# A change to a kernel

A Trainium2 kernel in raw Bass. Each change is traced through the code before it is run; then its result is given, and at the end why.

## The inputs

From the reference program:

~~~python
D_MODEL = 1024
BATCH = 1
SEQ = 512
DEPTH = 2
HEAD_DIM = 64
ROPE_THETA = 10000.0
NORM_EPS = 1e-6
BLOCK = 128
NEG_INF = -1e30
A_Q_HEADS = 8
A_KV_HEADS = 2
A_HALF_WINDOW = 128
B_GROUPS = ((128, 1), (512, 4), (2048, 16))
B_HEADS_PER_GROUP = 4
MOE_GROUPS = 4
EXPERTS_PER_GROUP = 8
N_EXPERTS = MOE_GROUPS * EXPERTS_PER_GROUP
EXPERT_TOP_K = 2
D_EXPERT = 256
MOE_CHUNK = 1024
A_Q_DIM = A_Q_HEADS * HEAD_DIM
A_KV_DIM = A_KV_HEADS * HEAD_DIM
B_DIM = B_HEADS_PER_GROUP * HEAD_DIM
IN_SPLITS = [A_Q_DIM, A_KV_DIM, A_KV_DIM] + [B_DIM] * (3 * len(B_GROUPS)) + [D_MODEL, D_MODEL]
D_IN = sum(IN_SPLITS)
IN_OFFSETS = [int(v) for v in np.cumsum(IN_SPLITS)[:-1]]
kernel_name = 'hybrid_gqa_dilated_hmoe_encoder'
_drawn_inputs = setup_inputs
def setup_inputs(seed: int = 0) -> dict:
    key = jax.random.key(seed)
    ks = jax.random.split(key, 16)
    f32 = jnp.float32
    nrm = lambda k, shape, scale: jax.random.normal(k, shape, f32) * scale
    return {
        'x': jax.random.normal(ks[0], (BATCH, SEQ, D_MODEL), f32),
        'attn_norm_g': 1.0 + nrm(ks[1], (DEPTH, D_MODEL), 0.01),
        'w_in': nrm(ks[2], (DEPTH, D_MODEL, D_IN), D_MODEL ** -0.5),
        'a_sink': nrm(ks[3], (DEPTH, A_Q_HEADS), 0.5),
        'w_branch_a': nrm(ks[4], (DEPTH, A_Q_DIM, D_MODEL), A_Q_DIM ** -0.5),
        'w_branch_b': nrm(ks[5], (DEPTH, B_DIM, D_MODEL), B_DIM ** -0.5),
        'w_out': nrm(ks[6], (DEPTH, D_MODEL, D_MODEL), D_MODEL ** -0.5),
        'ffn_norm_g': 1.0 + nrm(ks[7], (DEPTH, D_MODEL), 0.01),
        'w_router_group': nrm(ks[8], (DEPTH, D_MODEL, MOE_GROUPS), D_MODEL ** -0.5),
        'b_router_group': nrm(ks[9], (DEPTH, MOE_GROUPS), 0.01),
        'w_router_expert': nrm(ks[10], (DEPTH, D_MODEL, N_EXPERTS), D_MODEL ** -0.5),
        'b_router_expert': nrm(ks[11], (DEPTH, N_EXPERTS), 0.01),
        'w_exp_gate': nrm(ks[12], (DEPTH, N_EXPERTS, D_MODEL, D_EXPERT), D_MODEL ** -0.5),
        'w_exp_up': nrm(ks[13], (DEPTH, N_EXPERTS, D_MODEL, D_EXPERT), D_MODEL ** -0.5),
        'w_exp_down': nrm(ks[14], (DEPTH, N_EXPERTS, D_EXPERT, D_MODEL), D_EXPERT ** -0.5),
        'final_norm_g': 1.0 + nrm(ks[15], (D_MODEL,), 0.01),
    }
def setup_inputs(seed=0):
    import zlib
    import numpy as np
    out = dict(_drawn_inputs(seed))
    spreads = {}
    factors = {'attn_norm_g': 3.298,
     'a_sink': 64.0,
     'b_router_expert': 2.694,
     'final_norm_g': 32.805,
     'b_router_group': 6.032}
    for name, (base, spread) in spreads.items():
        noise = np.random.default_rng([zlib.crc32(name.encode()), seed]).standard_normal(out[name].shape)
        drawn = base * np.exp(spread * noise) if base else spread * noise
        out[name] = __import__('jax').numpy.asarray(drawn.astype(out[name].dtype))
    for name, factor in factors.items():
        out[name] = (out[name] * factor).astype(out[name].dtype)
    return out
~~~

## The kernel

This version passes the check below. Parts that the changes do not touch are left out, as marked.

~~~python
import math
from contextlib import ExitStack
import concourse.bass as bass
from concourse import mybir
FP32 = mybir.dt.float32
F32R = mybir.dt.float32r
BF16 = mybir.dt.bfloat16
I32 = mybir.dt.int32
U32 = mybir.dt.uint32
ALU = mybir.AluOpType
ACT = mybir.ActivationFunctionType
AX = mybir.AxisListType
P = 128
T = 512
TT = T // P
D = 1024
KD = D // P
DH = 64
EPS = 1e-6
SCALE = DH ** -0.5
NE = 32
NGRP = 4
EPG = NE // NGRP
FE = 256
CAP = 64
PAIRS = NE // 2
NEVER = 1000.0
TURN = 16
NLOG = NGRP + NE
RING = 3
PARTS = {2: 4, 3: 4, PAIRS - 3: 2, PAIRS - 2: 4, PAIRS - 1: 4}
WHOLE = [n for n in range(2, PAIRS) if n not in PARTS]
MORE_AT = {s: sum(1 for n in WHOLE if n % RING == s) for s in range(RING)}
PARAMS = KD * NLOG + NLOG + 2 * KD + 8
V, R = "v", "rope"
BLOCK_A = [(V, 0), (R, 4), (R, 0), (R, 1), (R, 2), (R, 3)]
BLOCK_B = [(V, 0), (V, 1), (V, 2), (R, 0), (R, 1), (R, 2), (R, 3), (R, 4), (R, 5)]
BLOCK_C = BLOCK_B[3:] + BLOCK_B[:3]
BLOCKS = [BLOCK_A, BLOCK_B, BLOCK_C]
QKV = [(b, kind, idx) for b, blk in enumerate(BLOCKS) for kind, idx in blk]
NQ = len(QKV)
NGATE = 3 * KD
NOUT = 8
NT = NQ + NGATE + NOUT
ROPES = [sum(1 for q in QKV[:i] if q[1] == R) for i in range(NQ + 1)]
VS = [sum(1 for q in QKV[:i] if q[1] == V) for i in range(NQ + 1)]
SWAPS = [(ROPES[NQ] + 1) // 2, ROPES[NQ] // 2]
BLOCK_AT = [0, len(BLOCK_A), len(BLOCK_A) + len(BLOCK_B)]
NSTEP_A, NSTEP_B = 16, 4
STEPS = NSTEP_A + 2 * NSTEP_B
NEEDS = {0: 0, NSTEP_A: 1, NSTEP_A + NSTEP_B: 2}
FILLED = (*range(12), 13, 14, 16, 18)
NB = 2 * NSTEP_B
CHUNKS = [(0, 1), (1, 2), (2, 3), (3, 0)]
def score_bank(u, h):
    if u < NSTEP_A:
        return (2, 0, 1, 3)[2 * (u % 2) + h]
    return (2 * (u - NSTEP_A) + h + 2) % 3
def attention_order():
    order, turned = [], [0]
    for i in range(BLOCK_AT[1] + 1):
        order.append(("tile", i))
        if i == 1:
            order.append(("turn", 0))
    order += [("scores", 0), ("scores", 1), ("scores", 2)]
    waiting, nxt = [BLOCK_AT[1]], BLOCK_AT[1] + 1
    order += [("turn", waiting.pop()), ("tile", nxt)]
    if QKV[nxt][1] == V:
        waiting.append(nxt)
    nxt += 1
    def next_tile():
        nonlocal nxt
        last = nxt
        if nxt < NQ:
            order.append(("tile", nxt))
            nxt += 1
        if waiting:
            order.append(("turn", waiting.pop(0)))
        if last < NQ and QKV[last][1] == V:
            waiting.append(last)
    for u in range(STEPS):
        order.append(("transpose", u))
        if u in FILLED:
            next_tile()
        elif waiting:
            order.append(("turn", waiting.pop(0)))
        if u == STEPS - 5:
            order.append(("split", NQ))
        if u == STEPS - 4:
            order.append(("split", NQ + 1))
        if u == STEPS - 3:
            order += [("gate", 0), ("lse", 0)]
        if u == STEPS - 2:
            order.append(("split", NQ + 2))
        if u:
            order.append(("values", u - 1))
        if u + 3 < STEPS:
            order.append(("scores", u + 3))
    order += [("mix", 0), ("mix", 1), ("join", 0), ("values", STEPS - 1), ("join", 1), ("gate", 1)]
    assert nxt == NQ and not waiting
    return order
ORDER = attention_order()
K_ORDER = [6, 7, 0, 1, 2, 3, 4, 5]
OUT_SLOT = [0, 1, 0, 1, 2, 3, 0, 1]
HALVES = [(0, 0), (1, 0), (0, 1), (1, 1), (2, 0), (3, 0), (2, 1), (3, 1)]
NH = len(HALVES)
C_COS, C_SIN, C_ID, C_TRI, C_ONE, C_IOTA = 0, 512, 1024, 1152, 1280, 1408
C_TOK = C_IOTA + CAP + TURN
C_THR = C_TOK + 8
C_END = C_THR + 8
MA, MB, MG = 3 * P, 4 * P, 2 * P
def hybrid_encoder(nc, x_in, stream, gu_w, dn_w, params, g_rows, consts, masks, out):
    L = stream.shape[0]
    y_rows = nc.dram_tensor("y_rows", (2 * T, D), FP32, kind="Internal").ap()
    h2_rows = nc.dram_tensor("h2_rows", (T, D), FP32, kind="Internal").ap()
    def at(name, offset, shape, dt):
        return nc.alloc_sbuf_tensor_at(name, [P, *shape], dt, offset=offset)
    def after(n):
        return -(-n // 32) * 32
    KB = 1024
    base = after(nc.sbuf_base)
    R_X, R_C, R_W, R_H, R_Q, R_S = (base + n * KB for n in (0, 16, 31, 79, 135, 183))
    x = at("x", R_X, [TT, D], FP32)
    cst = at("cst", R_C, [C_END], FP32)
    o = R_C + 4 * C_END
    mask_a = at("mask_a", o, [MA], BF16); o = after(o + 2 * MA)
    mask_b = at("mask_b", o, [3, MG], BF16); o = after(o + 2 * 3 * MG)
    mask_b12 = at("mask_b12", o, [2 * P], BF16); o = after(o + 4 * P)
    par = at("par", o, [PARAMS], FP32); o = after(o + 4 * PARAMS)
    wr = par[:, 0:KD * NLOG].rearrange("p (k n) -> p k n", n=NLOG)
    br = par[:, KD * NLOG:KD * NLOG + NLOG]
    g_col = par[:, KD * NLOG + NLOG:KD * NLOG + NLOG + KD]
    g2_col = par[:, KD * NLOG + NLOG + KD:KD * NLOG + NLOG + 2 * KD]
    sink = par[:, PARAMS - 8:PARAMS]
    nsink = at("nsink", o, [8], FP32); o = after(o + 32)
    info = at("info", o, [TT, NE, 2], F32R); o = after(o + 4 * TT * 2 * NE)
# ... lines 137 to 143 left out
    dn = [at(f"dn{i}", r + 32 * KB, [2, 2, D], FP32) for i, r in enumerate((R_W, R_H, R_Q))]
    h_hi = at("h_hi", R_H, [KD, T], F32R)
    h_lo = at("h_lo", R_H + 16 * KB, [KD, T], F32R)
    o_hi = at("o_hi", R_H + 32 * KB, [6, T], F32R)
    o_lo = at("o_lo", R_H + 44 * KB, [6, T], F32R)
# ... lines 149 to 169 left out
    W_AT = (R_S + 8 * KB, R_S + 16 * KB, R_Q + 32 * KB, R_Q + 40 * KB)
# ... lines 171 to 183 left out
    def c(a, n):
        return cst[:, a:a + n]
    ident = c(C_ID, P)
    _w = [0]
    def word(n, *shape):
        a = _w[0]
        _w[0] += n
        v = rt[:, a:a + n]
        if len(shape) == 2:
            v = v.rearrange("p (a b) -> p a b", b=shape[1])
        if len(shape) == 3:
            v = v.rearrange("p (a b c) -> p a b c", b=shape[1], c=shape[2])
        return v
# ... lines 197 to 208 left out
    rounds_i = at("rounds_i", R_C + 15 * KB - 64, [2 * 4], I32)
    ss, ms, rs = small[:, 0:4], small[:, 4:8], small[:, 8:12]
    nt1, nt2 = small[:, 12:16], small[:, 16:20]
    nmx, den, es = small[:, 20:24], small[:, 24:28], small[:, 28:32]
    nm2 = small[:, 32:36]
    rsum = small[:, 36:40]
    cnt_s = small[:, 56:64]
    spare = small[:, 64:65]
    ms_a, ss_a = small[:, 68:72], small[:, 72:76]
    swap, keep, w_first, w_second = (small[:, 96 + 4 * n:100 + 4 * n] for n in range(4))
# ... lines 219 to 225 left out
    with ctx:
        bank = [ctx.enter_context(nc.psum_tensor(f"bank{i}", [P, T], FP32)) for i in range(8)]
        def sem(name):
            return ctx.enter_context(nc.semaphore(name))
        def sems(*names):
            return [sem(n) for n in names]
# ... lines 232 to 237 left out
        hhi_ok, hlo_ok = sems("hhi_ok", "hlo_ok")
# ... lines 239 to 265 left out
        MASK_PARTS = ((ysc[0], 0, MA), (ysc[1], MA, MA + 2 * MG), (ov_sc, MA + 2 * MG, MA + 4 * MG))
        def need(eng, s, value):
            eng.wait_ge(s, value + ahead[s])
        held = sem("held")
        block = ctx.enter_context(nc.Block())
        def width(u):
            t = u % TT
            return (min(TT, t + 2) - max(0, t - 1)) * P if u < NSTEP_A else MB
        def by_residue(ap):
            return ap.rearrange("p (a c r) -> p r c a", c=4, r=4)
        def chunk(ap, k):
            if k:
                return ap[:, k * P - 64:(k + 1) * P - 64]
            return ap.rearrange("p (b n) -> p b n", n=64)[:, 0:8:7, :]
        def in_order(ap):
            return ap.rearrange("p (r c a) -> p r c a", r=4, c=4)
        def hold(eng, s, value):
            eng.wait_ge(s, value)
            eng.sem_inc(held, 1)
        def overflow(eng, l, body):
            hold(eng, route_ok, l + 1)
            extra = eng.value_load(rounds_i[0:1, bass.ds(2 * l, 1)], min_val=0, max_val=7)
            before = eng.value_load(rounds_i[0:1, bass.ds(2 * l + 1, 1)], min_val=0, max_val=7 * PAIRS * 2)
            with eng.If(extra > 0):
                with eng.Fori(0, extra) as r:
                    with eng.Fori(0, PAIRS) as p:
                        body(r, p, before + r * PAIRS + p)
        @block.sync
        def _(sp):
            for t in range(TT):
                sp.dma_start(x[:, t, :], x_in[t * P:(t + 1) * P, :]).then_inc(x_ld[t], 16)
            def load_tile(l, i):
                if i >= 2:
                    need(sp, hi_ok, l * NT + i - 1)
                    need(sp, lo_ok, l * NT + i - 1)
                else:
                    need(sp, hi_ok, l * NT)
                    need(sp, lo_ok, l * NT)
                sp.dma_start(raw[:, i % 2, :], stream[bass.ds(l, 1), i, :, :].rearrange("o p n -> p (o n)")).then_inc(raw_ld[i % 2], 16)
            def load_gu(l, p):
                s = p % RING
                sp.dma_start(gu[s][:, :, :, :].rearrange("p e k n -> p e (k n)"),
                             gu_w[bass.ds(l * PAIRS + p, 1), :, :, :].rearrange("o e p n -> p (o e) n")).then_inc(gu_ld[s], 16)
            def load_dn(l, p):
                s = p % RING
                sp.dma_start(dn[s][:, :, :, :].rearrange("p e k n -> p e (k n)"),
                             dn_w[bass.ds(l * PAIRS + p, 1), :, :, :].rearrange("o e p n -> p (o e) n")).then_inc(dn_ld[s], 16)
            def load_gu_part(l, p, q):
                w = KD // PARTS[p]
                sp.dma_start(gu[p % RING][:, :, q * w:(q + 1) * w, :].rearrange("p e k n -> p e (k n)"),
                             gu_w[bass.ds(l * PAIRS + p, 1), :, :, q * w * 2 * FE:(q + 1) * w * 2 * FE].rearrange(
                                 "o e p n -> p (o e) n")).then_inc(gu_part[p][q], 16)
            def load_dn_part(l, p, f):
                sp.dma_start(dn[p % RING][:, :, f, :],
                             dn_w[bass.ds(l * PAIRS + p, 1), :, :, f * D:(f + 1) * D].rearrange("o e p n -> p (o e) n")).then_inc(dn_part[p][f], 16)
            def load_piece(l, p, n):
                if n < 8:
                    e, k = divmod(n, 4)
                    dst, src = gu[p][:, e, 2 * k:2 * k + 2, :].rearrange("p k n -> p (k n)"), gu_w[bass.ds(l * PAIRS + p, 1), e, :, k * D:(k + 1) * D]
                    done = first_gu[p]
                else:
                    e, f = divmod(n - 8, 2)
                    dst, src = dn[p][:, e, f, :], dn_w[bass.ds(l * PAIRS + p, 1), e, :, f * D:(f + 1) * D]
                    done = first_dn[p]
                sp.dma_start(dst, src.rearrange("o p n -> p (o n)")).then_inc(done, 16)
            def swap_halves(l, i):
                if QKV[i][1] == V:
                    return
                r = ROPES[i]
                sp.wait_ge(pj_act, l * NQ + i + 1)
                if r >= 2:
                    sp.wait_ge(rope_ok, l * ROPES[NQ] + r - 1)
                for q in range(4):
                    sp.dma_start(swp[q * 32:q * 32 + 32, r % 2, :], pj[(q ^ 1) * 32:(q ^ 1) * 32 + 32, r % 2, :]).then_inc(sw_ld[r % 2], 16)
            for l in range(L):
                for i in range(NT):
                    if 4 <= i < NQ + 2:
                        swap_halves(l, i - 4)
                    if i == NQ + 2:
                        swap_halves(l, NQ - 2)
                        swap_halves(l, NQ - 1)
                    if i == 2 and l:
                        sp.wait_ge(yl_ld[1][TT - 1], l * 16)
                    if i >= 2 or l == 0:
                        load_tile(l, i)
                    if i == 1 and l == 0:
                        sp.dma_start(par[:, :], params[0, :, :]).then_inc(par_ld, 16)
                    if i == NQ + 3:
# ... lines 354 to 391 left out
                def more_experts(r, p, q):
                    sp.wait_ge(dn_ok, (l + 1) * PAIRS)
                    need(sp, ov_sc, q * 16)
                    sp.dma_start(gu[0][:, :, :, :].rearrange("p e k n -> p e (k n)"),
                                 gu_w[bass.ds(l * PAIRS + p, 1), :, :, :].rearrange("o e p n -> p (o e) n")).then_inc(ov_ld, 16)
                    sp.dma_start(dn[0][:, :, :, :].rearrange("p e k n -> p e (k n)"),
                                 dn_w[bass.ds(l * PAIRS + p, 1), :, :, :].rearrange("o e p n -> p (o e) n")).then_inc(ov_ld, 16)
# ... lines 399 to 401 left out
                def load_rows(k):
                    for t in range(TT):
                        sp.dma_start(yld[:, k, t, :], y_rows[k * T + t * P:k * T + (t + 1) * P, :]).then_inc(yl_ld[k][t], 16)
# ... lines 405 to 423 left out
            sp.wait_ge(out_st, 5 * 16)
        def tile_bank(i):
            return 6 + i % 2 if i < BLOCK_AT[1] else 6
        BANK_BEFORE = {i: max(j for j in range(i) if tile_bank(j) == tile_bank(i)) for i in range(2, NQ)}
        @block.tensor
        def _(pe):
            mm = nc.tensor.matmul
            def three(dst, a, b, start, stop):
                (ah, al), (bh, bl) = a, b
                mm(dst, ah, bh, start=start, stop=False)
                mm(dst, ah, bl, start=False, stop=False)
                return mm(dst, al, bh, start=False, stop=stop)
            def wt(i, k, n=P, s=None):
                s = i % 2 if s is None else s
                return w_hi[s][:, k * n:(k + 1) * n], w_lo[s][:, k * n:(k + 1) * n]
            def project(dst, i, k0=0, src=(h_hi, h_lo), kn=KD):
                for k in range(kn):
                    last = three(dst, wt(i, k0 + k), (src[0][:, k, :], src[1][:, k, :]), k == 0, k == kn - 1)
                return last
            def keep_busy(dst, times):
                for _ in range(times):
                    mm(dst, ident, c(C_COS, dst.shape[-1]), start=True, stop=True)
            pe.sem_inc(pv_ok, ahead[pv_ok])
            pe.wait_ge(cst_ld, 16)
            for l in range(L):
                for n in range(TT - 2):
                    pe.wait_ge(x_ok, l * TT + n + 1)
                    keep_busy(bank[7][:, :], 2)
                for t in range(TT):
                    pe.wait_ge(xn_ok[t], l + 1)
                    for k in range(KD):
                        last = nc.tensor.transpose(bank[k][:, t * P:(t + 1) * P], xn[:, t, k * P:(k + 1) * P], ident)
                    last.then_inc(xt_ok, 1)
                def qkv_tile(i, l=l):
                    need(pe, lo_ok, l * NT + i + 1)
                    if i >= 2:
                        before = BANK_BEFORE[i] + 1
                        pe.wait_ge(pj_act, l * NQ + before)
                    if i == 0:
                        for n, k in enumerate(K_ORDER):
                            pe.wait_ge(hlo_ok, l * KD + n + 1)
                            last = three(bank[tile_bank(i)][:, :], wt(i, k), (h_hi[:, k, :], h_lo[:, k, :]), n == 0, n == KD - 1)
                    else:
                        last = project(bank[tile_bank(i)][:, :], i)
                    last.then_inc(w_used, 1)
                def transpose_v(i, l=l):
                    n = VS[i]
                    pe.wait_ge(pj_act, l * NQ + i + 1)
                    if n:
                        pe.wait_ge(v_ok, l * VS[NQ] + n)
                    before = [w for w in ORDER[:ORDER.index(("turn", i))] if w[0] == "transpose"]
                    if before:
                        pe.wait_ge(pta_ok, l * STEPS + len(before))
                        pe.wait_ge(ptd_ok, l * NSTEP_A + min(len(before), NSTEP_A))
                    for t in range(TT):
                        last = nc.tensor.transpose(bank[5][:, t * P:(t + 1) * P], vt[:, n % 2, t * P:(t + 1) * P], ident)
                    last.then_inc(vt_ok, 1)
                def scores(u, l=l):
                    if u < NSTEP_A and u % TT == 0:
                        pe.wait_ge(rope_ok, l * ROPES[NQ] + 2 + u // TT)
                    elif u in NEEDS:
                        end = BLOCK_AT[NEEDS[u]] + len(BLOCKS[NEEDS[u]])
                        pe.wait_ge(rope_ok, l * ROPES[NQ] + ROPES[end])
                    need(pe, mx_ok, l * STEPS + max(0, u - 1))
                    if u < NSTEP_A:
                        j, t = divmod(u, TT)
                        k0, k1 = max(0, t - 1), min(TT, t + 2)
                        for h in range(2):
                            rows = slice(h * DH, (h + 1) * DH)
                            last = mm(bank[score_bank(u, h)][:, 0:(k1 - k0) * P], qk_a[rows, j, t * P:(t + 1) * P],
                                      qk_a[rows, 4, k0 * P:k1 * P], start=True, stop=True)
                    else:
                        pair, r = divmod(u - NSTEP_A, TT)
                        qk = qk_b[pair]
                        cols = slice(r * P, (r + 1) * P)
                        if u > NSTEP_A:
                            pe.wait_ge(mh_ok, l * NB + u - NSTEP_A)
                        c0, c1 = CHUNKS[r]
                        for n in ([None] if c0 and c1 else [0, 1]):
                            for h in range(2):
                                rows = slice(h * DH, (h + 1) * DH)
                                dst = bank[score_bank(u, h)]
                                if n is None:
                                    mm(dst[:, 0:MG], qk[rows, 0, cols], qk[rows, 1, c0 * P - 64:(c1 + 1) * P - 64], start=True, stop=True)
                                else:
                                    mm(dst[:, n * P:(n + 1) * P], qk[rows, 0, cols], chunk(qk[rows, 1, :], CHUNKS[r][n]), start=True, stop=True)
                        for g in (1, 2):
                            for h in range(2):
                                rows = slice(h * DH, (h + 1) * DH)
                                last = mm(bank[score_bank(u, h)][:, (g + 1) * P:(g + 2) * P], qk[rows, 2 * g, cols],
                                          qk[rows, 2 * g + 1, cols], start=True, stop=True)
                    last.then_inc(sc_ok, 1)
                def transposes(u, l=l):
# ... lines 517 to 520 left out
                    for h in range(2):
                        if h:
                            pe.wait_ge(ptd_ok, l * NSTEP_A + min(u, NSTEP_A))
                            turned = sum(1 for what, i in ORDER[:ORDER.index(("transpose", u))] if what == "turn")
                            pe.wait_ge(v_ok, l * VS[NQ] + turned)
                        for k in range(width(u) // P):
                            last = nc.tensor.transpose(bank[4 + h][:, k * P:(k + 1) * P], prob[s][:, h, k * P:(k + 1) * P], ident)
                    last.then_inc(tr_ok, 1)
                def values(u, l=l):
# ... lines 530 to 533 left out
                    if u in NEEDS:
                        end = BLOCK_AT[NEEDS[u]] + len(BLOCKS[NEEDS[u]])
                        pe.wait_ge(v_ok, l * VS[NQ] + VS[end])
                    if t == 0 and 0 < pair < 5:
                        pe.wait_ge(ohi_ok, l * 6 + pair)
                        pe.wait_ge(olo_ok, l * 6 + pair)
                    if t == 0 and pair == 5:
                        pe.wait_ge(o12_ok, l * 2 + 1)
                        pe.wait_ge(od_ok, l * 2 + 1)
# ... lines 543 to 550 left out
                    for b, terms in parts_of:
                        for n, (v, c0) in enumerate(terms):
                            for h in range(2):
                                last = mm(bank[b][h * DH:(h + 1) * DH, cols], v[:, h * DH:(h + 1) * DH], pt[u % 2][:, h, c0:c0 + P],
                                          start=n == 0, stop=n == len(terms) - 1)
                    last.then_inc(pv_ok, 1)
                def mix(p, l=l):
                    if p == 0:
                        pe.wait_ge(lse_ok, l + 1)
                        pe.wait_ge(pj_act, (l + 1) * NQ)
                        need(pe, mx_ok, (l + 1) * STEPS)
                    dst = bank[6 if p == 0 else 2]
                    for kind in range(2):
                        for t in range(TT):
                            for h in range(2):
                                one = 4 * (p * NSTEP_B + t) + 2 * h + kind
                                half = dst[h * DH:(h + 1) * DH, :]
                                out = by_residue(half)[:, t, :, :] if kind else half[:, t * P:(t + 1) * P]
                                last = mm(out, lse_b[:, one:one + 1].to_broadcast([P, DH]), ident, start=kind == 0 and t == 0,
                                          stop=kind == 1 and t == TT - 1)
                    last.then_inc(dm_ok, 1)
                def first_gate(g, l=l):
                    if g == 0:
                        need(pe, mx_ok, (l + 1) * STEPS - 1)
                    need(pe, lo_ok, l * NT + NQ + g + 1)
                    project(bank[g][:, :], NQ + g).then_inc(w_used, 1)
                act_on = {"tile": qkv_tile, "turn": transpose_v, "scores": scores, "transpose": transposes, "values": values,
                          "gate": first_gate, "mix": mix}
                for what, i in ORDER:
                    if what in act_on:
                        act_on[what](i)
                def gates(it, half, l=l):
                    b4, i0 = 4 * (half % 2), NQ + 3 * half
                    need(pe, sig_ok, l * 2 * KD + it * 4 + 2 * half)
                    need(pe, br_ok, l * KD + it * 2 + half)
                    for gte in range(2):
                        need(pe, lo_ok, l * NT + it * 6 + i0 + gte + 1)
                        project(bank[b4 + gte][:, :], i0 + gte).then_inc(w_used, 1)
                def branch(it, half, l=l):
                    b4, i0 = 4 * half, NQ + 3 * half
                    need(pe, lo_ok, l * NT + it * 6 + i0 + 3)
                    project(bank[b4 + 2][:, :], i0 + 2, 0, (o_hi, o_lo), 4)
                    for k in range(2):
                        last = three(bank[b4 + 3][:, :], wt(i0 + 2, 4 + k), (o_hi[:, 4 + k, :], o_lo[:, 4 + k, :]), k == 0, k == 1)
                    last.then_inc(w_used, 1)
                pe.wait_ge(olo_ok, l * 6 + 6)
# ... lines 597 to 604 left out
                def out_step(dh, kp, t, l=l):
                    i = NQ + NGATE + dh * 4 + kp
                    for kk in range(2):
                        k = 2 * kp + kk
                        last = three(bank[4 * dh + t][:, :], (m_hi[:, t, k, :], m_lo[:, t, k, :]),
                                     wt(i, kk, 512, OUT_SLOT[dh * 4 + kp]), k == 0, k == KD - 1)
                    return last
# ... lines 612 to 619 left out
                def turn_x(n, l=l):
                    t, half = HALVES[n]
                    pe.wait_ge(xo_ok, l * 2 * TT + half * TT + t + 1)
                    if n >= 3:
                        pe.wait_ge(xtra_ok, l * NH + n - 2)
                    for j in range(4):
                        k = 4 * half + j
                        b, c0 = (1 + j // 2, j % 2) if n == NH - 1 else (n % 3, j)
                        last = nc.tensor.transpose(bank[b][:, c0 * P:(c0 + 1) * P], x[:, t, k * P:(k + 1) * P], ident)
                    last.then_inc(xtr_ok, 1)
                def router_logits(n, l=l):
# ... lines 631 to 641 left out
                    last.then_inc(lg_ok, 1)
                def count(dst, c0, tri, first, last):
                    return mm(dst, c(C_TRI if tri else C_ONE, P), c0, start=first, stop=last)
                need(pe, br_ok, l * KD + KD + 1)
                BETWEEN = {(0, 3): [("x", 0), ("x", 1)], (1, 3): [("l", 0), ("l", 1), ("x", 2), ("x", 3)],
                           (2, 1): [("l", 2), ("l", 3), ("x", 4), ("x", 5)], (2, 3): [("l", 4), ("l", 5)],
                           (3, 1): [("x", 6)], (3, 3): [("l", 6), ("x", 7), ("l", 7)]}
                for t in range(TT):
                    for kp in range(4):
# ... lines 651 to 662 left out
                        if (t, kp) == (3, 1):
                            pe.wait_ge(rk_ok, 2 * l + 1)
                            count(bank[5][:, 0:2 * NE], asg[:, 0:2, :], True, True, False)
                            count(bank[5][:, NE:2 * NE], asg[:, 0, :], False, False, True).then_inc(rank_ok, 1)
                            for b in range(2, 4):
                                for a in range(2):
# ... lines 669 to 671 left out
                count(bank[6][:, 3 * NE:4 * NE], asg[:, 2, :], False, False, False)
                count(bank[6][:, 2 * NE:4 * NE], asg[:, 2:4, :], True, False, True).then_inc(rank_ok, 1)
                for a in range(TT):
                    last = count(bank[5][:, 0:NE], asg[:, a, :], False, a == 0, a == TT - 1)
                last.then_inc(cnt_ok, 1)
                def read_info(s, src, e0, done):
                    for t in range(TT):
                        last = mm(bank[7][:, 0:4], sel[:, s, t, :], src[:, t, e0:e0 + 2, :].rearrange("p e n -> p (e n)"),
                                  start=t == 0, stop=t == TT - 1)
                    last.then_inc(done, 1)
                def turn(s, done):
                    for k in range(KD):
                        last = nc.tensor.transpose(bank[2 + k // 4][:, (k % 4) * P:(k % 4 + 1) * P], xg[s][:, k * P:(k + 1) * P], ident)
                    last.then_inc(done, 1)
                def up_step(b, x_s, w_s, k):
                    for e in range(2):
                        last = mm(bank[b][e * CAP:(e + 1) * CAP, :], xgt[:, x_s, k, e * CAP:(e + 1) * CAP], gu[w_s][:, e, k, :],
                                  start=k == 0, stop=k == KD - 1)
                    return last
                def up(b, x_s, w_s, done):
                    for k in range(KD):
                        last = up_step(b, x_s, w_s, k)
                    last.then_inc(done, 1)
                def turn_z(done):
                    for f in range(2):
                        last = nc.tensor.transpose(bank[6][:, f * P:(f + 1) * P], z[:, f * P:(f + 1) * P], ident)
                    last.then_inc(done, 1)
                def down_step(w_s, half, f):
                    for e in range(2):
                        last = mm(bank[4 + half][e * CAP:(e + 1) * CAP, :], zt[:, f, e * CAP:(e + 1) * CAP],
                                  dn[w_s][:, e, f, half * T:(half + 1) * T], start=f == 0, stop=f == 1)
                    return last
                def down(w_s, done):
                    for half in range(2):
                        for f in range(2):
                            last = down_step(w_s, half, f)
                    last.then_inc(done, 1)
                n0 = l * PAIRS
                def landed(first, later, n):
                    if n < 2:
                        pe.wait_ge(first[n], (l + 1) * (8 if first is first_gu else 4) * 16)
                    else:
                        nth = sum(1 for p in WHOLE if p < n and p % RING == n % RING)
                        pe.wait_ge(later[n % RING], (l * MORE_AT[n % RING] + nth + 1) * 16)
                def where(n):
                    pe.wait_ge(sel_ok, n0 + n + 1)
                    if n:
                        pe.wait_ge(ix_ok, n0 + n)
                    read_info(n % 2, info, 2 * n, inf_ok)
                def rows_in(n):
                    pe.wait_ge(xg_ld[n % 2], (l * (PAIRS // 2) + n // 2 + 1) * 16)
                    if n:
                        pe.wait_ge(xtd_ok, 2 * (n0 + n))
                    turn(n % 2, xgt_ok)
# ... lines 726 to 768 left out
                def more_experts(r, p, q):
# ... lines 770 to 773 left out
                    pe.wait_ge(ov_ga, (q + 1) * 16)
                    turn(0, ov_xt)
                    pe.wait_ge(ov_xe, 2 * (q + 1))
                    pe.wait_ge(ov_ld, (q + 1) * 32)
# ... lines 778 to 785 left out
        def _(act):
# ... lines 787 to 790 left out
            def split_hi(l, i, it=0):
                act.wait_ge(raw_ld[i % 2], (l * (NT // 2) + it * 3 + i // 2 + 1) * 16)
                if i >= 2:
                    act.wait_ge(w_used, l * NT + it * 6 + i - 1)
                run(w_hi[i % 2][:, :], raw[:, i % 2, :], ACT.Copy).then_inc(hi_ok, 1)
            def split_out_hi(l, n):
                i, s = NQ + NGATE + n, OUT_SLOT[n]
                act.wait_ge(raw_ld[i % 2], (l * (NT // 2) + i // 2 + 1) * 16)
                if s < 2:
                    act.wait_ge(w_used, l * NT + NQ + NGATE + max(m for m in range(n) if OUT_SLOT[m] == s) + 1)
                else:
                    need(act, mlo_ok, l * KD + KD + 1)
                run(w_hi[s][:, :], raw[:, i % 2, :], ACT.Copy).then_inc(hi_ok, 1)
            def square(t, l):
                act.wait_ge(x_ok, l * TT + t + 1)
                run(xn[:, t, :], x[:, t, :], ACT.Square, accum_out=ss[:, t:t + 1]).then_inc(sq_ok, 1)
            def root(t, n):
                act.wait_ge(ms_ok, n + 1)
                run(rs[:, t:t + 1], ms[:, t:t + 1], ACT.Sqrt).then_inc(rt_ok, 1)
            def scale_x(t, l):
                act.wait_ge(rs_ok, l * (TT - 1) + t + 1)
                run(xn[:, t, :], x[:, t, :], ACT.Identity, scale=rs[:, t:t + 1]).then_inc(xn_ok[t], 1)
            def norm(l):
                for t in range(TT - 1):
                    square(t, l)
                    if t == TT - 2 and l < L:
                        scale_x(0, l)
                    root(t, 2 * l * TT + t)
            def load_table():
                run(spare, ms[:, 0:1], ACT.Sqrt)
            act.wait_ge(warm_ok, 1)
            load_table()
            norm(0)
            for l in range(L):
# ... lines 825 to 833 left out
                for k in K_ORDER:
                    run(h_hi[:, k, :], bank[k][:, :], ACT.Identity, scale=g_col[:, k:k + 1]).then_inc(hhi_ok, 1)
                def epilogue(i, l=l):
                    _b, kind, idx = QKV[i]
                    act.wait_ge(w_used, l * NT + i + 1)
                    src = bank[tile_bank(i)]
                    if kind == V:
                        n = VS[i]
                        if n >= 2:
                            act.wait_ge(vt_ok, l * VS[NQ] + n - 1)
                        if _b and not idx:
                            run(vt[:, n % 2, 0:P].rearrange("p (b n) -> p b n", n=64), chunk(src, 0), ACT.Copy)
                            run(vt[:, n % 2, P:T], src[:, 64:T - 64], ACT.Copy).then_inc(pj_act, 1)
                        elif _b:
                            run(in_order(vt[:, n % 2, :]), by_residue(src[:, :]), ACT.Copy).then_inc(pj_act, 1)
                        else:
                            run(vt[:, n % 2, :], src[:, :], ACT.Copy).then_inc(pj_act, 1)
                        return
                    r = ROPES[i]
                    if r >= 2:
                        act.wait_ge(pj_dve, l * ROPES[NQ] + r - 1)
                        act.wait_ge(sw_ld[r % 2], (l * SWAPS[r % 2] + r // 2) * 64)
                    run(pj[:, r % 2, :], src[:, :], ACT.Copy).then_inc(pj_act, 1)
                def exps(u, l=l):
                    need(act, mx_ok, l * STEPS + u + 1)
                    s = u % 2
                    if u < NSTEP_A:
                        run(es[:, 2 * s:2 * s + 2], nm2[:, 2 * s:2 * s + 2], ACT.Exp)
                    for h in range(2):
                        if u < NSTEP_A:
                            p = prob[u % 3][:, h, 0:width(u)]
                            last = run(p, p, ACT.Exp, bias=nmx[:, 2 * s + h:2 * s + h + 1], scale=-1.0,
                                       accum_out=rsum[:, 2 * s + h:2 * s + h + 1])
                        else:
                            for kind in range(2):
                                p = prob[u % 3][:, h, kind * MG:(kind + 1) * MG]
                                one = 4 * (u - NSTEP_A) + 2 * h + kind
                                last = run(p, p, ACT.Exp, bias=max_b[:, one:one + 1], scale=-1.0, accum_out=sum_b[:, one:one + 1])
                    last.then_inc(ex_ok, 1)
                def copy_pt(u, l=l):
                    act.wait_ge(tr_ok, l * STEPS + u + 1)
                    need(act, pv_ok, l * STEPS + max(0, u - 1))
                    last = run(pt[u % 2][:, 0, 0:width(u)], bank[4][:, 0:width(u)], ACT.Copy)
                    if u >= NSTEP_A:
                        last = run(pt[u % 2][:, 1, :], bank[5][:, :], ACT.Copy)
                    last.then_inc(pta_ok, 1)
                def copy_o(pair, l=l):
                    need(act, pv_ok, l * STEPS + 4 * pair + 4)
                    if pair < 4:
                        run(o_hi[:, pair, :], bank[7][:, :], ACT.Copy).then_inc(ohi_ok, 1)
                    else:
                        run(by_residue(o_far[:, pair - 4, :]), in_order(bank[3][:, :]), ACT.Copy).then_inc(o12_ok, 1)
                def logs(l=l):
                    act.wait_ge(ex_ok, (l + 1) * STEPS)
                    run(lse_b, sum_b, ACT.Ln).then_inc(ln_ok, 1)
                    run(spare, ms[:, 0:1], ACT.Sigmoid)
                def near_weight(p, l=l):
                    act.wait_ge(dm_ok, l * 2 + p + 1)
                    run(w_near[:, p, :], bank[6 if p == 0 else 2][:, :], ACT.Sigmoid).then_inc(wn_ok, 1)
                def join(p, l=l):
                    act.wait_ge(of_ok, l * 2 + p + 1)
                    run(o_hi[:, 4 + p, :], o_near[:, p, :], ACT.Copy).then_inc(ohi_ok, 1)
                for what, i in ORDER:
                    if what == "tile":
                        if 0 < i < NQ - 1:
                            split_hi(l, i + 1)
                        epilogue(i)
                    elif what == "scores" and i < 2:
                        exps(i)
                    elif what == "transpose":
                        copy_pt(i)
                        if i + 2 < STEPS:
                            exps(i + 2)
                    elif what == "split":
                        split_hi(l, i)
                    elif what == "lse":
                        logs()
                    elif what == "mix":
                        near_weight(i)
                    elif what == "join":
                        join(i)
                    elif what == "values" and i % TT == TT - 1:
                        copy_o(i // TT)
                with act.Fori(0, KD // 2) as it:
                    for half in range(2):
                        i0 = NQ + 3 * half
                        for gte in range(2):
                            act.wait_ge(w_used, l * NT + it * 6 + i0 + gte + 1)
                            if gte == 0:
                                need(act, br_ok, l * KD + it * 2 + half)
                            run(sg[:, half, gte, :], bank[4 * half + gte][:, :], ACT.Sigmoid).then_inc(sig_ok, 1)
                        split_hi(l, i0 + 3, it)
                        split_hi(l, i0 + 4, it)
                        act.wait_ge(sum_ok, l * KD + it * 2 + half + 1)
                        run(m_hi[:, :, bass.ds(it * 2 + half, 1), :].rearrange("p t o n -> p t (o n)"),
                            mab[:, half, 0, :].rearrange("p (t n) -> p t n", n=P), ACT.Copy).then_inc(mhi_ok, 1)
                        split_hi(l, i0 + 5, it)
# ... lines 931 to 937 left out
                def copy_xtr(n, l=l):
                    act.wait_ge(xtr_ok, l * NH + n + 1)
                    if n < 2:
                        need(act, lo_ok, (l + 1) * NT)
                    else:
                        act.wait_ge(lg_ok, l * NH + n - 1)
                    if n == NH - 1:
                        run(xtr[:, n % 2, 0:2, :], bank[1][:, 0:2 * P].rearrange("p (k n) -> p k n", k=2), ACT.Copy).then_inc(xtra_ok, 1)
                    else:
                        run(xtr[:, n % 2, :, :], bank[n % 3][:, :].rearrange("p (k n) -> p k n", k=4), ACT.Copy).then_inc(xtra_ok, 1)
                def square_b(t, l=l):
                    act.wait_ge(xo_ok, l * 2 * TT + TT + t + 1)
                    if t >= 2:
                        act.wait_ge(h2_st[t % 2], (2 * l + 1) * 16)
                    run(xn2[t % 2][:, T:D], x[:, t, T:D], ACT.Square, accum_out=ss[:, t:t + 1]).then_inc(sq_ok, 1)
                def h2_tile(t, l=l):
                    act.wait_ge(rs2_ok, l * TT + t + 1)
                    run(xn2[t % 2][:, :], x[:, t, :], ACT.Identity, scale=rs[:, t:t + 1]).then_inc(h2_ok, 1)
# ... lines 956 to 980 left out
                def y_half(n):
                    act.wait_ge(dn_ok, n0 + n + 1)
                    need(act, ysc[n % 2], (l * (PAIRS // 2) + n // 2) * 16)
                    run(yb[n % 2][:, 0:T], bank[4][:, :], ACT.Copy).then_inc(ya_ok, 1)
# ... lines 985 to 990 left out
                def more_experts(r, p, q):
                    act.wait_ge(ov_gu, q + 1)
                    run(sil[:, :], bank[0][:, 0:FE], ACT.Silu).then_inc(ov_sil, 1)
# ... lines 994 to 1002 left out
        def _(dve):
            v = nc.vector
            tt, ts, stt = v.tensor_tensor, v.tensor_scalar, v.scalar_tensor_tensor
            def masks_in():
                for s, _a, _b in MASK_PARTS:
                    dve.wait_ge(s, ahead[s])
                v.tensor_copy(mask_a[:, :], mask_f32[:, 0:MA])
                v.tensor_copy(mask_b[:, :, :], mask_f32[:, MA:MA + 3 * MG].rearrange("p (r n) -> p r n", n=MG))
                v.tensor_copy(mask_b12[:, :], mask_f32[:, MA + 3 * MG:MA + 4 * MG])
            v.memset(ms[:, 0:1], 1.0).then_inc(warm_ok, 1)
            dve.wait_ge(cst_ld, 16)
            v.memset(rounds_i[0:1, :], 0)
# ... lines 1015 to 1020 left out
            def split_lo(l, i, it=0):
                need(dve, hi_ok, l * NT + it * 6 + i + 1)
                tt(w_lo[i % 2][:, :], raw[:, i % 2, :], w_hi[i % 2][:, :].bitcast(FP32), ALU.subtract).then_inc(lo_ok, 1)
            def mean(t, n):
                one = slice(t, t + 1)
                dve.wait_ge(sq_ok, n + 1)
                ts(ms[:, one], ss[:, one], 1.0 / D, EPS, ALU.mult, ALU.add).then_inc(ms_ok, 1)
            def rstd(one, n):
                dve.wait_ge(rt_ok, n + 1)
                v.reciprocal(nt1[:, one], rs[:, one])
                v.drain()
                for t in range(one.start, one.stop):
                    t = slice(t, t + 1)
                    stt(nt2[:, t], nt1[:, t], nt1[:, t], ms[:, t], ALU.mult, ALU.mult)
                v.drain()
                ts(nt2[:, one], nt2[:, one], -0.5, 1.5, ALU.mult, ALU.add)
                v.drain()
                return tt(rs[:, one], nt1[:, one], nt2[:, one], ALU.mult)
            def split_out_lo(l, n):
                i, s = NQ + NGATE + n, OUT_SLOT[n]
                need(dve, hi_ok, l * NT + i + 1)
                tt(w_lo[s][:, :], raw[:, i % 2, :], w_hi[s][:, :].bitcast(FP32), ALU.subtract).then_inc(lo_ok, 1)
            def scale_x(t):
                ts(xn[:, t, :], x[:, t, :], rs[:, t:t + 1], None, ALU.mult).then_inc(xn_ok[t], 1)
            def last_two(l):
                n = 2 * l * TT
                rstd(slice(TT - 2, TT - 1), n + TT - 2).then_inc(rs_ok, 1)
                scale_x(1)
                mean(TT - 1, n + TT - 1)
                rstd(slice(TT - 1, TT), n + TT - 1)
                v.drain()
                scale_x(TT - 1)
# ... lines 1053 to 1059 left out
            for l in range(L):
# ... lines 1061 to 1064 left out
                for n, k in enumerate(K_ORDER):
                    dve.wait_ge(hhi_ok, l * KD + n + 1)
                    stt(h_lo[:, k, :], bank[k][:, :], g_col[:, k:k + 1], h_hi[:, k, :].bitcast(FP32), ALU.mult,
                        ALU.subtract).then_inc(hlo_ok, 1)
# ... lines 1069 to 1071 left out
                def epilogue(i, l=l):
                    b, kind, idx = QKV[i]
                    if kind == V:
                        return
                    r = ROPES[i]
                    dve.wait_ge(pj_act, l * NQ + i + 1)
                    if r >= 2:
                        dve.wait_ge(rope_ok, l * ROPES[NQ] + r - 1)
                    tt(rca[:, r % 2, :], pj[:, r % 2, :], c(C_COS, T), ALU.mult).then_inc(pj_dve, 1)
                def copy_v(i, l=l):
                    b, kind, idx = QKV[i]
                    n = VS[i]
                    dve.wait_ge(vt_ok, l * VS[NQ] + n + 1)
                    dst = v_b[b - 1][:, idx, :, :] if b else v_a[:, :, :]
                    v.tensor_copy(dst, bank[5][:, :].rearrange("p (t n) -> p t n", t=TT)).then_inc(v_ok, 1)
                def maxima(u, l=l):
                    dve.wait_ge(sc_ok, l * STEPS + u + 1)
# ... lines 1089 to 1137 left out
                def copy_pt(u, l=l):
                    dve.wait_ge(tr_ok, l * STEPS + u + 1)
                    need(dve, pv_ok, l * STEPS + max(0, u - 1))
                    v.tensor_copy(pt[u % 2][:, 1, 0:width(u)], bank[5][:, 0:width(u)]).then_inc(ptd_ok, 1)
                def copy_o(pair, l=l):
                    if pair < 4:
                        dve.wait_ge(ohi_ok, l * 6 + pair + 1)
                        tt(o_lo[:, pair, :], bank[7][:, :], o_hi[:, pair, :].bitcast(FP32), ALU.subtract).then_inc(olo_ok, 1)
                    else:
                        dve.wait_ge(o12_ok, l * 2 + pair - 3)
                        tt(o_near[:, pair - 4, :], bank[7][:, :], o_far[:, pair - 4, :], ALU.subtract).then_inc(od_ok, 1)
                def lse(l=l):
                    dve.wait_ge(ln_ok, l + 1)
                    logs, tops = (a.rearrange("p (n k) -> p n k", k=2) for a in (lse_b, max_b))
                    tt(logs[:, :, 0], logs[:, :, 0], tops[:, :, 0], ALU.subtract)
                    tt(logs[:, :, 1], tops[:, :, 1], logs[:, :, 1], ALU.subtract).then_inc(lse_ok, 1)
                def join(p, l=l):
                    dve.wait_ge(wn_ok, l * 2 + p + 1)
                    o = o_near[:, p, :]
                    v.drain()
                    tt(o, o, w_near[:, p, :], ALU.mult)
                    v.drain()
                    tt(o, o, o_far[:, p, :], ALU.add).then_inc(of_ok, 1)
                    dve.wait_ge(ohi_ok, l * 6 + 4 + p + 1)
                    tt(o_lo[:, 4 + p, :], o, o_hi[:, 4 + p, :].bitcast(FP32), ALU.subtract).then_inc(olo_ok, 1)
# ... lines 1163 to 1202 left out
                def add_out(dh, t, l=l):
                    half = slice(dh * T, (dh + 1) * T)
                    tt(x[:, t, half], x[:, t, half], bank[4 * dh + t][:, :], ALU.add).then_inc(xo_ok, 1)
# ... lines 1206 to 1211 left out
                def norm_tile(t, l=l):
                    n = (2 * l + 1) * TT + t
                    one = slice(t, t + 1)
                    dve.wait_ge(sq_ok, n + 1)
                    stt(ms[:, one], ss[:, one], 1.0 / D, ms_a[:, one], ALU.mult, ALU.add).then_inc(ms_ok, 1)
                def scale_tile(t, l=l):
                    rstd(slice(t, t + 1), (2 * l + 1) * TT + t).then_inc(rs2_ok, 1)
                def rows(ap):
                    return ap.rearrange("p (o n) -> p o n", o=1)
# ... lines 1221 to 1269 left out
                def rank_group(g, l=l):
                    two = slice(2 * g, 2 * g + 2)
                    v.drain()
                    dve.wait_ge(rank_ok, 2 * l + g + 1)
                    tt(rankm[:, two, :], rankm[:, two, :],
                       bank[5 + g][:, 2 * g * NE:(2 * g + 2) * NE].rearrange("p (t n) -> p t n", n=NE), ALU.add)
                    v.drain()
# ... lines 1277 to 1293 left out
                def choose(s, e0, done, tiles=range(TT), first=0):
                    src = rankm[:, :, bass.ds(e0, 2)]
                    for t in tiles:
                        last = tt(sel[:, s, t, :].rearrange("p (e n) -> p e n", e=2),
                                  c(C_IOTA + first, CAP).rearrange("p (o n) -> p o n", o=1).to_broadcast([P, 2, CAP]),
                                  src[:, t, :].rearrange("p (e o) -> p e o", o=1).to_broadcast([P, 2, CAP]), ALU.is_equal)
                    if done is not None:
                        last.then_inc(done, 1)
                def slots(n, done):
                    for e in range(2):
                        half = slice(e * CAP, (e + 1) * CAP)
                        last = ts(slot[half, n, :], bank[7][half, 2 * e:2 * e + 2], float(2 * T), None, ALU.add)
                    last.then_inc(done, 1)
                def turned(s, done):
                    for kh in range(2):
                        k4 = slice(4 * kh, 4 * kh + 4)
                        tt(xgt[:, s, k4, :], bank[2 + kh][:, :].rearrange("p (k n) -> p k n", k=4),
                           g2_col[:, k4].rearrange("p (k o) -> p k o", o=1).to_broadcast([P, 4, P]), ALU.mult).then_inc(done, 1)
                def y_half(n):
                    dve.wait_ge(dn_ok, n0 + n + 1)
                    need(dve, ysc[n % 2], (l * (PAIRS // 2) + n // 2) * 16)
                    v.tensor_copy(yb[n % 2][:, T:D], bank[5][:, :]).then_inc(yd_ok, 1)
# ... lines 1316 to 1415 left out
            def final(t, half):
                return stt(yld[:, 1, t, half], x[:, t, half], rs[:, t:t + 1], g_row[:, half], ALU.mult, ALU.mult)
# ... lines 1418 to 1430 left out
        def _(pool):
            g = nc.gpsimd
            pool.sem_inc(mlo_ok, ahead[mlo_ok] + 1)
            for l in range(L):
# ... lines 1435 to 1469 left out
                def gather(n, done):
                    pool.indirect_dma_start(out=xg[n % 2][:, :], out_offset=None, in_=h2_rows[:, :],
                                            in_offset=bass.IndirectOffsetOnAxis(ap=slot[:, n, 1:2].bitcast(U32), axis=0),
                                            bounds_check=T - 1, oob_is_err=False).then_inc(done, 16)
                def scatter(n, done):
                    pool.indirect_dma_start(out=y_rows[:, :], out_offset=bass.IndirectOffsetOnAxis(ap=slot[:, n, 0:1].bitcast(U32), axis=0),
                                            in_=yb[n % 2][:, :], in_offset=None, bounds_check=2 * T - 1, oob_is_err=False).then_inc(done, 16)
                for s in range(2):
                    pool.wait_ge(h2_st[s], (l + 1) * 2 * 16)
# ... lines 1479 to 1491 left out
                def more_experts(r, p, q):
                    hold(pool, ov_ix, q + 1)
                    gather(0, ov_ga)
                    hold(pool, ov_y, q + 1)
                    scatter(0, ov_sc)
# ... lines 1497 to 1525 left out
    def tile(cols):
        return w_in[:, :, cols].reshape(L, KD, P, len(cols)).transpose(0, 2, 1, 3)
# ... lines 1528 to 1555 left out
    def up(a):
        return a[:, across].reshape(L, NE, KD, P, FE).transpose(0, 1, 3, 2, 4)
# ... lines 1558 to 1564 left out
    order = [h for j in range(4) for h in (j, j + 4)]
# ... lines 1566 to 1570 left out
def kernel(**inputs):
# ... lines 1572 to 1578 left out
    args = [nc.dram_tensor(f"in_{n}", arrays[n].shape, FP32, kind="ExternalInput").ap() for n in names]
    args.append(nc.dram_tensor("out_x", (T, D), FP32, kind="ExternalOutput").ap())
# ... lines 1581 to 1584 left out
~~~

## The check

Each version is built for the chip and then run in the instruction-level simulator with its race detector on. The run must end, and the outputs must be finite and agree with the reference within bounds. A version can fail by a data race, a semaphore race, a deadlock, NaN or inf, wrong values, a read of memory that it has not written, or a refusal by the build. The simulator fills memory that was never written with NaN and refuses most reads of bytes that still belong to an earlier tile.

## Change 1, to the kernel above

~~~diff
--- before.py
+++ after.py
@@ -35,7 +35,7 @@
 V, R = "v", "rope"
 BLOCK_A = [(V, 0), (R, 4), (R, 0), (R, 1), (R, 2), (R, 3)]
 BLOCK_B = [(V, 0), (V, 1), (V, 2), (R, 0), (R, 1), (R, 2), (R, 3), (R, 4), (R, 5)]
-BLOCK_C = BLOCK_B[3:] + BLOCK_B[:3]
+BLOCK_C = BLOCK_B[3:7] + BLOCK_B[:1] + BLOCK_B[7:] + BLOCK_B[1:3]
 BLOCKS = [BLOCK_A, BLOCK_B, BLOCK_C]
 QKV = [(b, kind, idx) for b, blk in enumerate(BLOCKS) for kind, idx in blk]
 NQ = len(QKV)
@@ -82,8 +82,6 @@
         order.append(("transpose", u))
         if u in FILLED:
             next_tile()
-        elif waiting:
-            order.append(("turn", waiting.pop(0)))
         if u == STEPS - 5:
             order.append(("split", NQ))
         if u == STEPS - 4:
@@ -94,6 +92,8 @@
             order.append(("split", NQ + 2))
         if u:
             order.append(("values", u - 1))
+        if u not in FILLED and waiting:
+            order.append(("turn", waiting.pop(0)))
         if u + 3 < STEPS:
             order.append(("scores", u + 3))
     order += [("mix", 0), ("mix", 1), ("join", 0), ("values", STEPS - 1), ("join", 1), ("gate", 1)]
@@ -460,9 +460,14 @@
                         before = BANK_BEFORE[i] + 1
                         pe.wait_ge(pj_act, l * NQ + before)
                     if i == 0:
+                        dst = bank[tile_bank(i)][:, :]
                         for n, k in enumerate(K_ORDER):
+                            hi, lo = wt(i, k)
+                            pe.wait_ge(hhi_ok, l * KD + n + 1)
+                            mm(dst, hi, h_hi[:, k, :], start=n == 0, stop=False)
+                            mm(dst, lo, h_hi[:, k, :], start=False, stop=False)
                             pe.wait_ge(hlo_ok, l * KD + n + 1)
-                            last = three(bank[tile_bank(i)][:, :], wt(i, k), (h_hi[:, k, :], h_lo[:, k, :]), n == 0, n == KD - 1)
+                            last = mm(dst, hi, h_lo[:, k, :], start=False, stop=n == KD - 1)
                     else:
                         last = project(bank[tile_bank(i)][:, :], i)
                     last.then_inc(w_used, 1)
@@ -886,8 +891,9 @@
                 def logs(l=l):
                     act.wait_ge(ex_ok, (l + 1) * STEPS)
                     run(lse_b, sum_b, ACT.Ln).then_inc(ln_ok, 1)
-                    run(spare, ms[:, 0:1], ACT.Sigmoid)
                 def near_weight(p, l=l):
+                    if p == 0:
+                        run(spare, ms[:, 0:1], ACT.Sigmoid)
                     act.wait_ge(dm_ok, l * 2 + p + 1)
                     run(w_near[:, p, :], bank[6 if p == 0 else 2][:, :], ACT.Sigmoid).then_inc(wn_ok, 1)
                 def join(p, l=l):
~~~

### Trace

1. The hunks in order.
 - BLOCK_C: the order becomes R0-R3, V0, R4, R5, V1, V2. This touches QKV, ROPES, VS and the tile indices 15-23.
 - attention_order, removal: a turn on an unfilled step no longer precedes `values`.
 - attention_order, addition: that turn now sits between `values(u-1)` and `scores(u+3)`. It touches bank 5, vt, vt_ok and v_ok.
 - qkv_tile, i == 0: the wait on hlo_ok before all three products becomes hhi_ok before two and hlo_ok before the third. It touches bank 6, h_hi, h_lo and w slot 0.
 - logs / near_weight: the dummy Sigmoid on `spare` moves from after Ln to before the first dm_ok wait.

2. BLOCK_C counts. NQ is 24, with A = 0-5, B = 6-14 and C = 15-23. In C the ropes are 15, 16, 17, 18, 20, 21 (r = 11..16) and the values tiles are 19, 22, 23 (n = 4, 5, 6). ROPES[24] = 17, VS[24] = 7 and SWAPS = [9, 8], all as before. The final assert asks nxt == 24: 8 is reached before the loop and FILLED has 16 entries, so it holds.

3. ORDER by hand.
 - u=0: tile 8, turn 7. u=1: tile 9, turn 8. u=2..10: tiles 10-18.
 - u=11: tile 19, and waiting becomes [19]. u=12: transpose 12, values 11, turn 19, scores 15.
 - u=13: tile 20. u=14: tile 21. u=16: tile 22. u=17: values 16, turn 22, scores 20.
 - u=18: tile 23, with waiting empty at the pop. u=19: values 18, turn 23, scores 22.
 The waiting list ends empty, so the assert passes.

4. Can PE stall on the new rope position? `scores(20)` waits for 17 ropes. The last rope, tile 21, is projected at u=14. Its swap is issued in sync's iteration i = 25, after load_tile(24), which needs hi_ok and lo_ok at 23, the split of tile 22. ACT makes that split at tile 21, `split_hi(l, i + 1)`. The swap also needs pj_act 22, from the epilogue of tile 21. None of these needs scores 20. At i == 26 the two extra swaps are for tiles 22 and 23, both V, and return at once. Where GpSimd finishes a rope is left out, so the printed part shows no cycle.

5. vt slots: tile 22 (n=5) waits vt_ok 4, the turn of n=3, which used slot 1. Tile 23 (n=6) waits vt_ok 5, the turn of tile 19 in slot 0. Both turns precede these tiles in ORDER.

6. Does the moved turn collide in bank 5? Turn 19 has 13 transposes before it and waits pta_ok 13 and ptd_ok 13, so copy_pt(12) has read bank 5. copy_pt(12) waits tr_ok 13 and pv_ok 11. Turn 22 waits pta_ok 18, and ACT reads bank 5 for u=17 before that increment. The next transposes(13) waits v_ok for turned = 5, and transposes(18) for 6. values(20), at u=21, waits v_ok 7, and turn 23 was at u=19. The pta_ok and ptd_ok waits of the turns and the v_ok waits of the transposes are computed from ORDER and follow the move.

7. v_b[1] idx 0 is now written from u=12 instead of a later step. Its address is in left-out lines, so nothing is claimed. The host's packing order is left out too.

8. Sigmoid move: on ACT, `run(spare, ms[:, 0:1], ACT.Sigmoid)` now follows the last exps and copies. Its operands are the same SBUF words and it carries no semaphore. `near_weight(0)` follows `logs` in ORDER. No printed writer of ms lies between the two places. The result in spare is used nowhere, so this is a table preload.

9. Tile 0. `tile_bank(0)` is 6 + 0 = 6, so dst is bank 6. Bank 6 also holds the transposed x for k = 6: `nc.tensor.transpose(bank[k]...)`. K_ORDER begins with 6. ACT reads bank 6 in `run(h_hi[:, k, :], bank[k][:, :], ...)` and increments hhi_ok to l*8 + 1. VectorE then waits hhi_ok l*8 + 1 and reads the same bank: `stt(h_lo[:, k, :], bank[k][:, :], g_col..., h_hi...)`, incrementing hlo_ok to l*8 + 1.

10. Old trip n=0: PE waited hlo_ok l*8 + 1 before its first write, so both reads of bank 6 were complete. New trip n=0: PE waits only hhi_ok l*8 + 1, then `mm(dst, hi, h_hi[:, k, :], start=n == 0, stop=False)` overwrites all 512 columns of bank 6. The same increment releases VectorE's read of bank 6. The hlo_ok wait stands after two matmuls that have already written the bank.

11. Does another wait order them? Before the branch PE has `need(pe, lo_ok, l * NT + i + 1)`, the low split of tile 0. It would help only if VectorE made that split after its h_lo loop. The lines around that loop (1061-1064 and 1069-1071) are left out. The old per-k hlo_ok waits, and bank 6 coming first in K_ORDER, would serve no purpose under that arrangement, so the split most likely comes earlier. For i == 0 there is no pj_act wait. xn_ok and the transposes precede both sides. Nothing else printed orders the read before the write.

12. Later trips: n=1 reads h_hi for k=7, produced before hhi_ok l*8 + 2. Its writes still go to bank 6, after hlo_ok l*8 + 1. A middle trip, n=4 (k=2), and the last, n=7 (k=5), likewise touch only bank 6. Operands are guarded by hhi_ok and hlo_ok at the right count, and the same three products accumulate with one start and one stop. Only the first two matmuls of n=0 are exposed.

13. The Trainium skill's PSUM page says that a TensorE write and a VectorE read of one bank and quadrant at the same time raise PSUM_COLLISION, and that nothing in the chip arbitrates. Here the bytes are the same as well, so h_lo for k=6 could also be computed from partial products.

14. Weighing: the reordered blocks, the moved turns and the Sigmoid close on the printed lines. The tile 0 write into bank 6 against VectorE's read is unordered in the first layer on every schedule, unless a hidden split order closes it. The forecast is a data race on bank 6, met before any wrong value could reach the output comparison.

Verdict before the run: it fails with a data race (chance of passing: 7 in 100).

### Result

The version failed with a data race.

~~~text
PsumBankConflict: PSUM bank conflict (core 0): PE WRITE(bank6) and the earlier DVE READ(bank6) both use PSUM bank 6, partitions 0-31, and nothing orders them: the earlier instruction is DVE instruction #26 and engine PE is only synchronized with DVE instructions through #24.
Prior Instruction I-8392 : DVE TensorScalarPtr wait:S[hhi_ok]>=1 out=[dt.float32r@h_lo_67_set+3072:[[4096, 128], [1, 512]]] in=[dt.float32@bank6_set:[[512, 128], [1, 512]], dt.float32@par_54_set+330:[[348, 128], [1, 1]], dt.float32@h_hi_66_set+3072:[[4096, 128], [1, 512]]] op0=AluOpType.mult reverse0=False op1=AluOpType.subtract reverse1=False apply_transpose=False is_tensor_scalar_addr=False is_scalar_tensor_tensor=True is_tensor_tensor_scan=False negate_second_output=False  update:S[hlo_ok]++1
Current Instruction I-1118 :  PE Matmult wait:S[hhi_ok]>=1 out=[dt.float32@bank6_set:[[512, 128], [1, 512]]] in=[dt.float32r@h_hi_66_set+3072:[[4096, 128], [1, 512]], dt.float32r@w_hi0_96_set+768:[[1024, 128], [1, 128]]] start_tensor_calc=True stop_tensor_calc=False tile_size=(128, 128) tile_position=(0, 0) 
~~~

## Trying a fix

Steps 9 and 10 found this fault. The PE Matmult into bank6 waits only hhi_ok>=1; DVE instruction #26, reading bank6 for h_lo offset 3072 (k=6), increments hlo_ok. PE knows DVE only through #24, so hlo_ok must precede the first write.

~~~diff
--- before.py
+++ after.py
@@ -462,4 +462,5 @@
                     if i == 0:
                         dst = bank[tile_bank(i)][:, :]
+                        pe.wait_ge(hlo_ok, l * KD + 1)
                         for n, k in enumerate(K_ORDER):
                             hi, lo = wt(i, k)
~~~

The added wait puts DVE's read of bank 6 before the first Matmult in every layer. Later products keep their split waits and write only bank 6. Increments of hlo_ok come from one engine in order, and DVE does not need tile 0 for them, so no cycle is added. The remaining risk is what the early failure hid: the left-out placement of v_b[1], GpSimd's rope order and the host packing after the BLOCK_C change. The printed counts close. Chance of passing: 77 in 100.

The patched version passed the check.

The run confirms that the added wait orders the reported read before tile 0's first write; the patched version was not run on a chip. The patch cures the fault. It gives up only the overlap of the first two products of k = 6 with VectorE's making of `h_lo` for that k; the split waits of the other seven k stay. The new BLOCK_C, the moved turns and the moved Sigmoid passed together, and none was tested alone.

## Why change 1 failed

The deciding rule is from the Trainium skill's PSUM page: accesses of two engines to PSUM must be guarded by bank and quadrant, and a TensorE write against a VectorE read there raises `PSUM_COLLISION`. Before the change the `hlo_ok` wait ahead of `three(...)` gave that guard. A chip would be harmed: the page reports wrong data for colliding readers, and even without overlap in time a late reader would take partial products into `h_lo` (not run).

The trace in hindsight. The forecast before the first run was right, by the true cause. Steps 9 and 10 decided it. One phrase of step 8 is too wide: the moved Sigmoid follows the last `exps` and `copy_pt`, but `copy_o(5)` and the copies in `join` come after it on ScalarE. This changes nothing in the result.

Step 11 rested on left-out lines: it took the low split of tile 0 to come most likely before the `h_lo` loop. The message bears this out, since the `lo_ok` wait did not order PE behind the read.

The patched version keeps the new BLOCK_C, the moved turns, the moved Sigmoid and the split waits of tile 0. Its pass agrees with steps 2 to 8 and ends the doubt of step 7 for the simulator.

To carry over. When a PE wait is relaxed to the semaphore of its operand, check what else the old wait covered, above all the last read of the PSUM bank that the first matmul overwrites.
